# A change to a kernel

A Trainium2 kernel in Tile. Each change is traced through the code before it is run; then its result is given, and at the end why.

## The inputs

From the reference program:

~~~python
D_MODEL = 1024
BATCH = 1
SEQ = 1024
DEPTH = 1
HEAD_DIM = 64
SSM_WIDTH = 3 * D_MODEL // 8
FFT_WIDTH = D_MODEL // 4
ATT_WIDTH = D_MODEL - SSM_WIDTH - FFT_WIDTH
SSM_GROUP = 16
SSM_GROUPS = SSM_WIDTH // SSM_GROUP
SSM_STATE = 64
FFT_HEADS = FFT_WIDTH // HEAD_DIM
N_Q_HEADS = ATT_WIDTH // HEAD_DIM
N_KV_HEADS = 2
GQA_GROUP = N_Q_HEADS // N_KV_HEADS
KV_WIDTH = N_KV_HEADS * HEAD_DIM
IN_WIDTH = SSM_WIDTH + FFT_WIDTH + ATT_WIDTH + 2 * KV_WIDTH
WINDOW = 128
BLOCK = 128
KV_SPAN = 3 * BLOCK
D_FF = ((8 * D_MODEL // 3 + 255) // 256) * 256
DT_MIN = 1e-3
DT_MAX = 1e-1
RMS_EPS = 1e-6
NEG_INF = -1e30
N_ATT_HEADS = 8
ATT_HEAD_DIM = 64
ATT_WIDTH_2 = N_ATT_HEADS * ATT_HEAD_DIM
KV_LATENT = 128
IDX_HEADS = 4
IDX_DIM = 64
TOPK_MAX = 256
Q_BLOCK = 128
N_MLP_GROUPS = 8
MLP_GROUP_DIM = 64
MLP_WIDTH = N_MLP_GROUPS * MLP_GROUP_DIM
CHUNK = 128
MIX_WIDTH = ATT_WIDTH_2 + MLP_WIDTH
D_FF_2 = 2816
DEEPNORM_ALPHA = float((2 * DEPTH) ** 0.25)
LN_EPS = 1e-5
def setup_inputs(seed=0):
    out = dict(first_inputs(seed))
    for name, value in second_inputs(seed + 1).items():
        if name != "x":
            out[name + "_2"] = value
    return out
def setup_inputs(seed=0):
    import zlib
    import numpy as np
    out = dict(_drawn_inputs(seed))
    spreads = {}
    factors = {'lam_re': 6.665, 'kv_norm_g_2': 2.704}
    for name, (base, spread) in spreads.items():
        noise = np.random.default_rng([zlib.crc32(name.encode()), seed]).standard_normal(out[name].shape)
        drawn = base * np.exp(spread * noise) if base else spread * noise
        out[name] = __import__('jax').numpy.asarray(drawn.astype(out[name].dtype))
    for name, factor in factors.items():
        out[name] = (out[name] * factor).astype(out[name].dtype)
    return out
~~~

## The kernel

This version passes the check below. Parts that the changes do not touch are left out, as marked.

~~~python
from contextlib import ExitStack
import numpy as np
import concourse.bass as bass
import concourse.tile as tile
from concourse import mybir
F32 = mybir.dt.float32
F32R = mybir.dt.float32r
I32 = mybir.dt.int32
AF = mybir.ActivationFunctionType
OP = mybir.AluOpType
AX = mybir.AxisListType.X
S = 1024
D = 1024
KT = 8
NF = 22
FF = 2816
ALPHA = float(2.0 ** 0.25)
LN_EPS = 1e-5
RMS_EPS = 1e-6
class Kern:
    def __init__(self, tc, A, C, out, ctx):
        self.tc, self.nc, self.A, self.C, self.out = tc, tc.nc, A, C, out
        self.cst = ctx.enter_context(tc.tile_pool(name="cst", bufs=1))
        self.xt = ctx.enter_context(tc.tile_pool(name="xt", bufs=1))
        self.accp = ctx.enter_context(tc.tile_pool(name="accp", bufs=1))
# ... lines 26 to 29 left out
        self.xh = self.xt.tile([128, KT, S], F32R, name="xh")
        self.xl = self.xt.tile([128, KT, S], F32R, name="xl")
        self.acc = self.accp.tile([128, 8, 1024], F32, name="acc")
        self.ident = self.cst.tile([128, 128], F32, name="ident")
        self.nc.sync.dma_start(out=self.ident, in_=C["ident"])
    def bankA(self, shape, dt=F32):
        return self.psA.tile(shape, dt, name="bA", tag="bA")
    def bankB(self, shape, dt=F32):
        return self.psB.tile(shape, dt, name="bB", tag="bB")
    def copy(self, out, in_, scale=None):
        if scale is None:
            self.nc.scalar.activation(out=out, in_=in_, func=AF.Copy)
        else:
            self.nc.scalar.activation(out=out, in_=in_, func=AF.Copy, scale=scale)
    def tt(self, out, a, b, op):
        self.nc.vector.tensor_tensor(out=out, in0=a, in1=b, op=op)
    def ts(self, out, a, s1, op0, s2=None, op1=None):
        if op1 is None:
            self.nc.vector.tensor_scalar(out=out, in0=a, scalar1=s1, scalar2=None, op0=op0)
        else:
            self.nc.vector.tensor_scalar(out=out, in0=a, scalar1=s1, scalar2=s2, op0=op0, op1=op1)
    def stt(self, out, a, s, b, op0, op1):
        self.nc.vector.scalar_tensor_tensor(out=out, in0=a, scalar=s, in1=b, op0=op0, op1=op1)
    def split(self, hi, lo, src):
        self.copy(hi, src)
        self.tt(lo, src, hi.bitcast(F32), OP.subtract)
    def mm3(self, out, wh, wl, xh, xl, start, stop):
        mm = self.nc.tensor.matmul
        mm(out, lhsT=wh, rhs=xh, start=start, stop=False)
        mm(out, lhsT=wh, rhs=xl, start=False, stop=False)
        mm(out, lhsT=wl, rhs=xh, start=False, stop=stop)
    def acc_tile(self, t, n=None):
        a = self.acc[:, t, :]
        return a if n is None else a.rearrange("p (n d) -> p n d", n=n)
    def raw(self, shape):
        return self.wp.tile(list(shape), F32, name="wr", tag="wr", bufs=3)
    def load_cols(self, w, c0, n=256):
        r = self.raw([128, KT, n])
        self.nc.sync.dma_start(out=r, in_=w[:, c0:c0 + n].rearrange("(k p) c -> p k c", p=128))
        return r
    def load_rows(self, w, r0, n=2):
        r = self.raw([128, n, 1024])
        self.nc.sync.dma_start(out=r, in_=w[r0:r0 + n * 128, :].rearrange("(k p) c -> p k c", p=128))
        return r
    def wsplit(self, src, shape):
        h = self.wp.tile(list(shape), F32R, name="wh", tag="wh", bufs=4)
# ... lines 76 to 83 stand in the diff
        for _ in range(3):
            self.tt(t, y, v, OP.mult)
            self.tt(t, t, y, OP.mult)
# ... lines 87 to 96 stand in the diff
                ps = self.bankB([128, 512])
                for j in range(2):
                    (gh, gl), (h, l) = gs[j], ws[j]
                    nc.tensor.matmul(ps, lhsT=gh[:, tk], rhs=h[:, cols], start=j == 0, stop=False)
                    nc.tensor.matmul(ps, lhsT=gh[:, tk], rhs=l[:, cols], start=False, stop=False)
                    nc.tensor.matmul(ps, lhsT=gl[:, tk], rhs=h[:, cols], start=False, stop=j == 1)
                if first:
                    self.copy(acc[:, t, cols], ps)
                else:
# ... lines 106 to 187 stand in the diff
        self.ones = cst.tile([128, 128], F32, name="ones")
        nc.vector.memset(self.ones, 1.0)
        parts = [("c", 8), ("b_ada", 48), ("g_pre_mix", 8), ("g_pre_ffn", 8), ("ln1_g_2", 8), ("ln1_b_2", 8),
                 ("ln2_g_2", 8), ("ln2_b_2", 8), ("g_post_mix", 8), ("g_post_ffn", 8)]
        self.col_at, n = {}, 0
        self.cols = cst.tile([128, 120], F32, name="cols")
        with self.tc.tile_pool(name="sv", bufs=1) as pool:
            rows = pool.tile([120, 128], F32, name="rows")
            for name, m in parts:
                nc.scalar.dma_start(out=rows[n:n + m, :], in_=A[name][0].rearrange("(r p) -> r p", p=128))
# ... lines 198 to 200 left out
            nc.tensor.transpose(ps, rows, self.ident[:120, :120])
            self.copy(self.cols, ps)
    def col(self, name, k, n=1):
        at = self.col_at[name] + k
        return self.cols[:, at:at + n]
    def mod_part(self, j, pool):
        a = pool.tile([128, 1024], F32, name="modp", tag="modp", bufs=1)
        for k in range(0, KT, 2):
            r = self.raw([128, 2, 1024])
            self.nc.sync.dma_start(out=r, in_=self.A["w_ada"][0, k * 128:(k + 2) * 128, j * 1024:(j + 1) * 1024]
                                   .rearrange("(k p) c -> p k c", p=128))
            for i in range(2):
                cc = self.col("c", k + i)
                if k + i == 0:
                    self.ts(a, r[:, i, :], cc, OP.mult)
                else:
                    self.stt(a, r[:, i, :], cc, a, OP.mult, OP.add)
        return a
    def mod_cols(self, j, out, pool):
        a = self.mod_part(j, pool)
        ps = self.bankB([128, 8])
# ... lines 222 to 224 left out
        self.tt(out, ps, self.col("b_ada", 8 * j, 8), OP.add)
    def mod_rows(self, j, gain, pool):
        g = pool.tile([128, 8], F32, name="mcol", tag="mcol")
        self.mod_cols(j, g, pool)
        self.tt(g, g, self.col(gain, 0, 8), OP.mult)
        ps = self.bankB([8, 128])
# ... lines 231 to 236 left out
    def to_xt(self, xs, pair, xh, xl, pool, scale=None, bias=None, n=KT, at=0):
        nc = self.nc
        tk = slice(pair * 256, pair * 256 + 256)
        for k in range(0, n, 2):
            d = slice(at + k, at + k + 2)
            ps = self.bankB([128, 2, 256])
            for i in range(2):
                for t in range(2):
                    nc.tensor.transpose(ps[:, i, t * 128:(t + 1) * 128], xs[t][:, (k + i) * 128:(k + i + 1) * 128],
                                        self.ident)
            if scale is None:
# ... lines 248 to 256 stand in the diff
    def ssm_params(self, pool):
        nc, A, tc = self.nc, self.A, self.tc
        tt, ts, stt = self.tt, self.ts, self.stt
        N = 24
        self.Bb = pool.tile([128, 2, N, 16], F32, name="Bb")
        self.PW = pool.tile([128, 2, 9, N], F32, name="PW")
        self.BK = pool.tile([128, 2, 7, N], F32, name="BK")
        self.rho = pool.tile([128, N], F32, name="rho")
        self.Ct = pool.tile([128, 2, 12, 16], F32, name="Ct")
        self.dsk = pool.tile([32, 12, 16], F32, name="dsk")
        with tc.tile_pool(name="sp", bufs=1) as tp:
# ... lines 268 to 271 left out
            rows = tmp(shape=(N, 3, 128))
            ld = tmp(shape=(N, 2))
            nc.scalar.dma_start(out=rows[:, 0, :], in_=A["lam_re"][0].rearrange("d (g h) p -> (d g) (h p)", h=2))
            nc.scalar.dma_start(out=rows[:, 1, :], in_=A["lam_im"][0].rearrange("d (g h) p -> (d g) (h p)", h=2))
            nc.scalar.dma_start(out=ld, in_=A["log_dt"][0].rearrange("d (g h) -> (d g) h", h=2))
            nc.vector.tensor_copy(out=rows[:, 2, :].rearrange("n (h p) -> n h p", h=2),
                                  in_=ld[:, :, None].to_broadcast([N, 2, 64]))
            ps = self.bankB([128, 3, N])
            for i in range(3):
                nc.tensor.transpose(ps[:, i, :], rows[:, i, :], self.ident[:N, :N])
# ... lines 282 to 285 left out
            for i, nm in enumerate(("b_re", "b_im")):
                nc.scalar.dma_start(out=Braw[:, i], in_=A[nm][0].rearrange("d (g h) p c -> (h p) (d g) c", h=2))
            Crow = tmp(shape=(96, 2, 2, 128))
            for i, nm in enumerate(("c_re", "c_im")):
# ... lines 290 to 292 left out
            for h in range(2):
                nc.scalar.dma_start(out=self.dsk[h * 16:h * 16 + 16], in_=A["d_skip"].rearrange(
                    "o (g h c) -> o h g c", h=2, c=16)[:, h].to_broadcast([16, 12, 16]))
            m16 = tmp(shape=(32, 16))
            nc.scalar.dma_start(out=m16, in_=self.C["m16"])
            tt(self.dsk, self.dsk, m16[:, None, :].to_broadcast([32, 12, 16]), OP.mult)
# ... lines 299 to 304 left out
            def exp(out, x):
# ... lines 306 to 310 left out
                stt(r, k, -0.693359375, r, OP.mult, OP.add)
                stt(r, k, 2.12194440054690583e-4, r, OP.mult, OP.add)
                ts(p, r, 1.0 / 5040, OP.mult)
                for c in (1.0 / 720, 1.0 / 120, 1.0 / 24, 1.0 / 6, 0.5, 1.0):
                    stt(p, p, c, r, OP.add, OP.mult)
# ... lines 316 to 326 left out
            t, n, r, r2, sn, cs, b0, b1, q0 = (tmp() for _ in range(9))
# ... lines 328 to 330 left out
            stt(r, n, -1.5703125, th, OP.mult, OP.add)
            stt(r, n, -4.837512969970703e-4, r, OP.mult, OP.add)
            stt(r, n, -7.54978995489188e-8, r, OP.mult, OP.add)
            tt(r2, r, r, OP.mult)
            ts(sn, r2, 2.7557313707070068e-06, OP.mult)
            for c in (-0.00019841269841201856, 0.008333333333331650, -0.16666666666666666):
                stt(sn, sn, c, r2, OP.add, OP.mult)
            stt(sn, sn, 1.0, r, OP.add, OP.mult)
            ts(cs, r2, 2.48015872888517045e-05, OP.mult)
            for c in (-0.00138888888873056412, 0.0416666666666666019, -0.5):
                stt(cs, cs, c, r2, OP.add, OP.mult)
# ... lines 342 to 411 left out
    def ssm_weights(self, b, pool, E):
        nc = self.nc
        q0 = 4 * b
        def tt(o, a, c, op):
            E.tensor_tensor(out=o, in0=a, in1=c, op=op)
# ... lines 417 to 422 left out
        uv = pool.tile([128, 2, 8, 64], F32, name="suv", tag="tmp")
        u, v = uv[:, 0], uv[:, 1]
        ri_t = pool.tile([128, 2112], F32, name="prep", tag="RI")
        w2 = ri_t[:, 0:576].rearrange("p (q e c) -> p q e c", q=4, e=9)
# ... lines 427 to 503 left out
    def ssm_u(self, b, ps, pool):
        nc = self.nc
        up = pool.tile([128, 8, 128], F32, name="up", tag="up")
# ... lines 507 to 511 left out
        nc, tt = self.nc, self.tt
# ... lines 513 to 577 left out
        ps = self.bankA([128, 8, 128])
# ... lines 579 to 595 left out
    def fft_weights(self, pool, sc):
        nc, C = self.nc, self.C
        cw = pool.tile([128, 2, 2, 128], F32, name="cw")
# ... lines 599 to 603 left out
        ps = self.bankB([128, 2, 2, 64])
# ... lines 605 to 612 left out
        nc, C, tt = self.nc, self.C, self.tt
# ... lines 614 to 638 left out
        ps = self.bankB([1, 256])
# ... lines 640 to 659 left out
    def window(self, qT, kz, v, ch, cl, pool):
        nc, A, C = self.nc, self.A, self.C
# ... lines 662 to 667 left out
        for n in range(8):
            kb = [m for m in (n - 1, n, n + 1) if 0 <= m < 8]
            W = 128 * len(kb)
            off = (kb[0] - n + 1) * 128
            P = [self.wp.tile([128, 2, 384], F32, name="P", tag=tg, bufs=4) for tg in ("wh", "wl", "wh")]
            st = pool.tile([128, 5, 6], F32, name="st", tag="st", bufs=2)
            for h in range(6):
# ... lines 675 to 678 left out
                bias = ba[:, h, off:off + W] if h < 5 else bb[:, off:off + W]
# ... lines 680 to 707 left out
    def proj(self, unit, xh, xl):
        h, l = unit
        ps = self.bankA([128, 2, 512])
        for half in range(2):
            c = slice(half * 512, half * 512 + 512)
            for k in range(KT):
                self.mm3(ps[:, half, :], h[:, k, :], l[:, k, :], xh[:, k, c], xl[:, k, c], k == 0, k == KT - 1)
        return ps
    def flat(self, ps):
        return ps.rearrange("p a n -> p (a n)")
    def mixer1(self):
        tc, nc, A, C, cst = self.tc, self.nc, self.A, self.C, self.cst
        xh, xl = self.xh, self.xl
        p1 = tc.tile_pool(name="p1", bufs=1)
        with p1 as pp:
            gs = cst.tile([128, 8], F32, name="gs_m")
            sh = cst.tile([128, 8], F32, name="sh_m")
            xs = []
            with tc.tile_pool(name="n1", bufs=1) as pool:
                for t in range(8):
                    a = self.acc_tile(t)
                    nc.sync.dma_start(out=a, in_=A["x"][0, t * 128:(t + 1) * 128, :])
                    xs.append(a)
                self.mod_cols(0, sh, pool)
                self.mod_cols(1, gs, pool)
                self.stt(gs, gs, 1.0, self.col("g_pre_mix", 0, 8), OP.add, OP.mult)
                self.first_norm(xs, range(8), pool)
                for pair in range(4):
                    self.to_xt(xs[2 * pair:2 * pair + 2], pair, xh, xl, pool, gs, sh)
            self.ssm_params(pp)
            w = A["w_in"][0]
            def unit(r, j):
                return self.wsplit(r[:, :, j * 128:(j + 1) * 128], [128, KT, 128])
# ... lines 741 to 745 left out
            with tc.tile_pool(name="ssm", bufs=1) as pool:
                Ud = []
                r = self.load_cols(w, 0)
                Ud.append(self.ssm_u(0, self.proj(unit(r, 0), xh, xl), pool))
                Ud.append(self.ssm_u(1, self.proj(unit(r, 1), xh, xl), pool))
                r = self.load_cols(w, 256)
                Ud.append(self.ssm_u(2, self.proj(unit(r, 0), xh, xl), pool))
                W = self.ssm_weights(0, pool, nc.vector)
                self.ssm_scan(0, Ud[0], W, pool, yT[0])
                self.copy(fT[0], self.flat(self.proj(unit(r, 1), xh, xl)))
                r = self.load_cols(w, 512, 128)
                self.copy(fT[1], self.flat(self.proj(unit(r, 0), xh, xl)))
                r = self.load_cols(w, 1024)
                ps = self.flat(self.proj(unit(r, 0), xh, xl))
                for i in range(2):
                    a, z = slice(i * 64, i * 64 + 64), slice(64 - i * 64, 128 - i * 64)
                    self.copy(kz[i][a], ps[a])
                    nc.gpsimd.memset(kz[i][z], 0.0)
                ps = self.flat(self.proj(unit(r, 1), xh, xl))
                vt = pool.tile([128, 1024], F32, name="vt", tag="up")
                self.copy(vt, ps)
                ps = self.bankA([128, 8, 128])
# ... lines 768 to 770 left out
                ra, rb = self.load_cols(w, 640, 192), self.load_cols(w, 832, 192)
                for j in range(3):
                    h = self.wp.tile([128, KT, 128], F32R, name="wh", tag="wh", bufs=4)
                    l = self.wp.tile([128, KT, 128], F32R, name="wl", tag="wl", bufs=4)
                    for i, rr in enumerate((ra, rb)):
                        c = slice(i * 64, i * 64 + 64)
                        self.split(h[:, :, c], l[:, :, c], rr[:, :, j * 64:j * 64 + 64])
                    self.copy(qT[j], self.flat(self.proj((h, l), xh, xl)), scale=0.125)
                ch, cl = xh, xl
                yT[1] = None
                with tc.tile_pool(name="fft", bufs=1) as fp:
                    sc = self.raw([128, 1668])
                    cw = self.fft_weights(fp, sc)
                    self.fft(fT, cw, ch, cl, sc)
                for b in (1, 2):
                    yT[b] = self.acc_tile(4 + b)
                    W = self.ssm_weights(b, pool, nc.vector)
                    self.ssm_scan(b, Ud[b], W, pool, yT[b])
            with tc.tile_pool(name="att", bufs=1) as pool:
                self.window(qT, kz, v, ch, cl, pool)
                self.ssm_glu(yT, ch, cl, pool)
    def first_norm(self, xs, ts_, pool, n=4):
        ts_ = list(ts_)
        for a in range(0, len(ts_), n):
            g = ts_[a:a + n]
            ss = pool.tile([128, len(g)], F32, name="ss", tag="ss", bufs=2)
            for i, t in enumerate(g):
                junk = self.bankA([128, 1024])
                self.sumsq(ss[:, i:i + 1], xs[t], junk)
            self.ts(ss, ss, 1.0 / D, OP.mult, RMS_EPS, OP.add)
# ... lines 801 to 807 stand in the diff
        self.ts(ss, ss, 1.0 / D, OP.mult, RMS_EPS, OP.add)
        r = self.rsqrt(pool, ss, 1, tag)
        self.stt(junk, y, r[:, 0:1], gt, OP.mult, OP.mult)
        self.tt(out, junk, x, OP.add)
    def mixer1_out(self):
        tc, nc, A = self.tc, self.nc, self.A
        ch, cl = self.xh, self.xl
        w = A["w_out"][0]
        self.x1d = self.dram.tile([S, D], F32, name="x1d")
        with tc.tile_pool(name="wo", bufs=1) as pool:
            gs = self.cst.tile([128, 8], F32, name="gs_f")
            sh = self.cst.tile([128, 8], F32, name="sh_f")
            with tc.tile_pool(name="md", bufs=1) as mp:
                row = self.mod_rows(2, "g_post_mix", mp)
                self.mod_cols(3, sh, mp)
                self.mod_cols(4, gs, mp)
                self.stt(gs, gs, 1.0, self.col("g_pre_ffn", 0, 8), OP.add, OP.mult)
            W = []
            for k in range(0, KT, 2):
                r = self.raw([128, 2, 1024])
# ... lines 828 to 835 left out
                for i in range(2):
                    if k + i < 4:
                        W.append(self.wsplit(r[:, i, :], [128, 1024]))
                    else:
                        h = pool.tile([128, 1024], F32R, name=f"oh{k + i}")
                        l = pool.tile([128, 1024], F32R, name=f"ol{k + i}")
                        self.split(h, l, r[:, i, :])
                        W.append((h, l))
            gt = self.raw([128, 1024])
            nc.gpsimd.dma_start(out=gt, in_=row.to_broadcast([128, 1024]))
            xs = []
            for t in range(8):
                x = self.acc_tile(t)
                nc.sync.dma_start(out=x, in_=A["x"][0, t * 128:(t + 1) * 128, :])
                tk = slice(t * 128, (t + 1) * 128)
                ps = self.bankA([128, 2, 512])
                for half in range(2):
                    c = slice(half * 512, half * 512 + 512)
                    for i, k in enumerate((3, 4, 5, 6, 7, 0, 1, 2)):
                        h, l = W[k]
                        nc.tensor.matmul(ps[:, half, :], lhsT=ch[:, k, tk], rhs=h[:, c], start=i == 0, stop=False)
                        nc.tensor.matmul(ps[:, half, :], lhsT=ch[:, k, tk], rhs=l[:, c], start=False, stop=False)
                        nc.tensor.matmul(ps[:, half, :], lhsT=cl[:, k, tk], rhs=h[:, c], start=False, stop=i == 7)
                self.residual(self.flat(ps), gt, x, x, pool, "r1", 2)
                nc.gpsimd.dma_start(out=self.x1d[tk, :], in_=x)
                xs.append(x)
                if t % 2:
                    self.first_norm2(xs[t - 1:t + 1], pool)
                    self.to_xt(xs[t - 1:t + 1], t // 2, ch, cl, pool, gs, sh)
    def first_norm2(self, xs, pool):
        ss = pool.tile([128, len(xs)], F32, name="ss2", tag="ss2", bufs=2)
        for i, x in enumerate(xs):
            junk = self.t4(pool, 2)
            self.sumsq(ss[:, i:i + 1], x, junk)
        self.ts(ss, ss, 1.0 / D, OP.mult, RMS_EPS, OP.add)
        r = self.rsqrt(pool, ss, len(xs), "fn2")
        for i, x in enumerate(xs):
            self.ts(x, x, r[:, i:i + 1], OP.mult)
    def ffn1(self):
        tc, nc, A = self.tc, self.nc, self.A
        xh, xl, acc = self.xh, self.xl, self.acc
        wu = A["w_up"][0]
        with tc.tile_pool(name="ffc", bufs=1) as pool:
            cw = pool.tile([128, 176], F32, name="cw")
            rows = pool.tile([88, 2, 128], F32, name="cwr")
            for i in range(4):
                src = A["conv_w"][0, i] if i < 3 else A["conv_b"][0]
                nc.scalar.dma_start(out=rows[(i % 2) * 44:(i % 2) * 44 + 44, i // 2, :],
                                    in_=src.rearrange("(r p) -> r p", p=128))
            ps = self.bankB([128, 2, 88])
# ... lines 886 to 910 stand in the diff
                if t == 0:
# ... lines 912 to 918 stand in the diff
                pair.append(x)
# ... lines 920 to 926 stand in the diff
        w = A["w_in_2"][0]
        tt, ts, stt, copy = self.tt, self.ts, self.stt, self.copy
        off = {}
        n = 0
        for b in range(2, 8):
            off[b] = n
            n += (b + 1) * 128
        with tc.tile_pool(name="p2", bufs=1) as p2:
            cc = self.raw([128, 2048])
            cn, cT = cc[:, :1024].rearrange("p (t c) -> p t c", t=8), cc[:, 1024:]
# ... lines 937 to 939 left out
            with tc.tile_pool(name="p3", bufs=1) as p3:
# ... lines 941 to 943 left out
                t4 = [p3.tile([128, 1024], F32, name=f"q{i}", tag=f"q{i}") for i in range(4)]
                r = self.load_cols(w, 896, 68)
                h = self.wp.tile([128, KT, 128], F32R, name="wh", tag="wh", bufs=4)
                l = self.wp.tile([128, KT, 128], F32R, name="wl", tag="wl", bufs=4)
                nc.gpsimd.memset(h[:, :, 68:].bitcast(F32), 0.0)
                nc.gpsimd.memset(l[:, :, 68:].bitcast(F32), 0.0)
                self.split(h[:, :, :68], l[:, :, :68], r)
                kw = self.acc_tile(7)
                copy(kw, self.flat(self.proj((h, l), xh, xl)))
                kz = [t4[2], t4[3]]
# ... lines 954 to 957 left out
                ps = self.bankA([128, 8, 128])
                for t in range(8):
                    nc.tensor.transpose(ps[:, t, :], kw[:, t * 128:(t + 1) * 128], ident)
                copy(wi, ps[:, :, 64:68], scale=0.5)
                r = self.load_cols(w, 640, 256)
                for j in range(2):
                    copy(t4[j], self.flat(self.proj(self.wsplit(r[:, :, j * 128:(j + 1) * 128], [128, KT, 128]),
                                                    xh, xl)))
                for b in range(2, 8):
                    W = (b + 1) * 128
                    s = sc[:, off[b]:off[b] + W]
                    for hd in range(4):
                        ps = self.bankA([128, 1024])
                        for a in range(0, W, 512):
                            e = min(W, a + 512)
                            nc.tensor.matmul(ps[:, a:e], lhsT=t4[hd // 2][:, b * 128:(b + 1) * 128],
                                             rhs=kz[hd % 2][:, a:e], start=True, stop=True)
                        rl = p3.tile([128, 1024], F32, name="rl", tag="rl", bufs=2)
                        nc.scalar.activation(out=rl[:, :W], in_=ps[:, :W], func=AF.Relu, scale=0.125)
                        if hd == 0:
                            ts(s, rl[:, :W], wi[:, b, 0:1], OP.mult)
                        else:
                            stt(s, rl[:, :W], wi[:, b, hd:hd + 1], s, OP.mult, OP.add)
                r = self.load_cols(w, 512, 128)
                ct = self.acc_tile(6)
                copy(ct, self.flat(self.proj(self.wsplit(r, [128, KT, 128]), xh, xl)))
                ps = self.bankA([128, 8, 128])
# ... lines 985 to 987 left out
                nc.gpsimd.dma_start(out=kvg, in_=A["kv_norm_g_2"].to_broadcast([128, 128]))
# ... lines 989 to 993 left out
                ts(ss, ss, 1.0 / 128, OP.mult, LN_EPS, OP.add)
                rr = self.rsqrt(p2, ss, 8, "c")
                tt(cn, cn, rr[:, :, None].to_broadcast([128, 8, 128]), OP.mult)
                tt(cn, cn, kvg[:, None, :].to_broadcast([128, 8, 128]), OP.mult)
                ps = self.bankA([128, 8, 128])
# ... lines 999 to 1002 left out
                for q in range(4):
                    r = self.load_cols(w, 964 + 256 * q, 256)
                    ws = [self.wsplit(r[:, 4 * i:4 * i + 4, :], [128, 4, 256]) for i in range(2)]
                    for t in range(8):
                        tk = slice(t * 128, (t + 1) * 128)
                        ps = self.bankB([128, 256])
                        for k in range(KT):
                            hh, ll = ws[k // 4][0][:, k % 4, :], ws[k // 4][1][:, k % 4, :]
                            self.mm3(ps, xh[:, k, tk], xl[:, k, tk], hh, ll, k == 0, k == KT - 1)
                        nc.scalar.activation(out=acc[:, t, q * 256:(q + 1) * 256], in_=ps, func=AF.Gelu_apprx_tanh)
                for j2 in range(2):
                    r = self.load_cols(w, 256 * j2, 256)
                    for j in range(2):
                        copy(t4[2 * j2 + j], self.flat(self.proj(self.wsplit(
# ... lines 1017 to 1037 left out
    def topk(self, sc, off, caus, pool):
        nc = self.nc
        tt, ts, stt = self.tt, self.ts, self.stt
# ... lines 1041 to 1043 left out
        keep = caus[:, 2, :]
# ... lines 1045 to 1082 left out
        one = self.ones[:, 0:1]
        for i, b in enumerate(B):
            W = (b + 1) * 128
# ... lines 1086 to 1093 left out
    def gmlp(self, pool):
        nc, A, C, acc = self.nc, self.A, self.C, self.acc
# ... lines 1096 to 1106 left out
        ps = self.bankA([128, 8, 128])
        for i in range(8):
            nc.tensor.transpose(ps[:, i, :], wr[:, i, :], self.ident)
        self.tt(wsT, ps, tri[:, None, :].to_broadcast([128, 8, 128]), OP.mult)
        bs = pool.tile([128, 8], F32, name="bs")
        ps = self.bankB([128, 8])
        nc.tensor.transpose(ps, br, self.ident[:8, :8])
        self.copy(bs, ps)
        mv = pool.tile([128, 8, 2], F32, name="gmv")
        for t in range(8):
            st = pool.tile([128, 6], F32, name="gst", tag="gst", bufs=2)
            nc.vector.bn_stats(out=st, in_=acc[:, t, 512:])
            nc.vector.bn_aggr(out=mv[:, t, :], in_=st)
        v = pool.tile([128, 8], F32, name="gv")
        self.ts(v, mv[:, :, 1], LN_EPS, OP.add)
        r = self.rsqrt(pool, v, 8, "g")
        for t in range(8):
            x = acc[:, t, 512:]
            self.ts(x, x, mv[:, t, 0:1], OP.subtract, r[:, t:t + 1], OP.mult)
            nc.gpsimd.tensor_tensor(out=x, in0=x, in1=g, op=OP.mult)
            nc.gpsimd.tensor_tensor(out=x, in0=x, in1=b, op=OP.add)
        for i in range(8):
            ps = self.bankB([128, 8, 64])
            c = slice(i * 64, i * 64 + 64)
            for t in range(8):
                nc.tensor.matmul(ps[:, t, :], lhsT=wsT[:, i, :], rhs=acc[:, t, 512 + i * 64:576 + i * 64],
                                 start=True, stop=True)
            self.stt(acc[:, :, c], ps, bs[:, i:i + 1], acc[:, :, c], OP.add, OP.mult)
        for p in range(4):
            self.to_xt([acc[:, 2 * p, :], acc[:, 2 * p + 1, :]], p, self.xh, self.xl, None, n=4, at=4)
    def sparse(self, sc, off, caus, cn, cT, wuv, pool):
        nc, acc, xh, xl = self.nc, self.acc, self.xh, self.xl
        for b in range(8):
            W = (b + 1) * 128
            tk = slice(b * 128, (b + 1) * 128)
            po = self.bankB([128, 4, 128])
            for hh in range(2):
                P = [self.wp.tile([128, 1024], F32, name="P", tag=("wh", "wl")[hd % 2], bufs=4) for hd in range(4)]
                st = pool.tile([128, 4, 4], F32, name="sst", tag="sst", bufs=2)
                for i in range(4):
                    hd = 4 * hh + i
                    ps = self.bankA([128, 1024])
                    for a in range(0, W, 512):
                        e = min(W, a + 512)
                        nc.tensor.matmul(ps[:, a:e], lhsT=acc[:, hd, tk], rhs=cT[:, a:e], start=True, stop=True)
                    if b < 2:
                        bias = caus[:, 1 - b:2, :].rearrange("p a b -> p (a b)")
                    else:
                        bias = sc[:, off[b]:off[b] + W]
                    nc.vector.tensor_tensor_reduce(out=P[i][:, :W], in0=ps[:, :W], in1=bias, scale=1.0,
                                                   scalar=-3.0e38, op0=OP.add, op1=OP.max,
                                                   accum_out=st[:, 0, i:i + 1])
                self.ts(st[:, 1, :], st[:, 0, :], -1.0, OP.mult)
                for i in range(4):
                    p = P[i][:, :W]
                    nc.scalar.activation(out=p, in_=p, func=AF.Exp, bias=st[:, 1, i:i + 1],
                                         accum_out=st[:, 2, i:i + 1])
                nc.vector.reciprocal(out=st[:, 3, :], in_=st[:, 2, :])
                for i in range(4):
                    p = P[i][:, :W]
                    self.ts(p, p, st[:, 3, i:i + 1], OP.mult)
# ... lines 1168 to 1178 left out
                for i in range(4):
                    hd = 4 * hh + i
                    r = slice((hd % 2) * 64, (hd % 2) * 64 + 64)
                    nc.tensor.matmul(po[r, hd // 2, :], lhsT=wuv[:, hd, :], rhs=ol[:, i, :], start=True, stop=True)
            self.split(xh[:, 0:4, tk], xl[:, 0:4, tk], po)
    def mixer2_out(self):
        tc, nc, A = self.tc, self.nc, self.A
        xh, xl, acc = self.xh, self.xl, self.acc
        w = A["w_out_2"][0]
        with tc.tile_pool(name="wo2", bufs=1) as pool:
            W = []
            for k in range(0, KT, 2):
                r = self.load_rows(w, k * 128)
                for i in range(2):
                    if k + i < 4:
                        W.append(self.wsplit(r[:, i, :], [128, 1024]))
                    else:
                        h = pool.tile([128, 1024], F32R, name=f"oh{k + i}")
# ... lines 1197 to 1203 stand in the diff
                ps = self.bankA([128, 2, 512])
                for half in range(2):
                    c = slice(half * 512, half * 512 + 512)
                    for k in range(KT):
                        h, l = W[k]
# ... lines 1209 to 1215 stand in the diff
        self.small_vectors()
        self.mixer1()
# ... lines 1218 to 1227 stand in the diff
    ang = 2 * np.pi * ((i[:, None] * i[None, :]) % 1024) / 1024
    h = np.arange(64)
    ah = 2 * np.pi * ((h[:, None] * h[None, :]) % 64) / 64
    dfth = np.zeros((128, 2, 128))
    for a, fn in enumerate((np.cos, np.sin)):
        for b in range(2):
            dfth[b * 64:b * 64 + 64, a, b * 64:b * 64 + 64] = fn(ah) / 256
    alt = np.ones((128, 516))
    alt[:, :512] = (-1.0) ** i
    alt[:, 512:514] = ((-1.0) ** np.arange(128))[:, None]
# ... lines 1238 to 1255 left out
_INS = [
    "x", "c", "w_ada", "b_ada", "g_pre_mix", "g_post_mix", "g_pre_ffn", "g_post_ffn", "w_in", "lam_re", "lam_im",
    "log_dt", "b_re", "b_im", "c_re", "c_im", "d_skip", "w_glu", "w_fft", "sink", "w_out", "w_up", "conv_w", "conv_b",
    "w_down", "ffn1_w1_2", "ffn1_w3_2", "ffn1_w2_2", "ln1_g_2", "ln1_b_2", "w_in_2", "kv_norm_g_2", "w_uk_2",
    "w_uv_2", "gmlp_ln_g_2", "gmlp_ln_b_2", "gmlp_ws_2", "gmlp_bs_2", "w_out_2", "ln2_g_2", "ln2_b_2", "ffn2_w1_2",
    "ffn2_w3_2", "ffn2_w2_2", "ln3_g_2", "ln3_b_2",
]
def kernel(**inputs):
# ... lines 1264 to 1268 left out
    A = {n: nc.dram_tensor("in_" + n, a.shape, F32, kind="ExternalInput").ap() for n, a in arrays.items()}
    C = {n: nc.dram_tensor("const_" + n, a.shape, F32, kind="ExternalInput").ap() for n, a in consts.items()}
# ... lines 1271 to 1278 left out
~~~

## The check

Each version is built for the chip and then run in the instruction-level simulator with its race detector on. The run must end, and the outputs must be finite and agree with the reference within bounds. A version can fail by a data race, a semaphore race, a deadlock, NaN or inf, wrong values, a read of memory that it has not written, or a refusal by the build. The simulator fills memory that was never written with NaN and refuses most reads of bytes that still belong to an earlier tile. Tile gives a tile its slot at its first write; tiles of one tag take their slots in the order in which the code first writes them, while other ready work may be reordered; a deadlock over slots is found when the kernel is built.

## Change 1, to the kernel above

~~~diff
--- before.py
+++ after.py
@@ -76,8 +76,9 @@
         l = self.wp.tile(list(shape), F32R, name="wl", tag="wl", bufs=4)
         self.split(h, l, src)
         return h, l
-    def rsqrt(self, pool, v, n, tag):
-        y = pool.tile([128, n], F32, name="rs_y", tag=tag + "y", bufs=2)
+    def rsqrt(self, pool, v, n, tag, y=None):
+        if y is None:
+            y = pool.tile([128, n], F32, name="rs_y", tag=tag + "y", bufs=2)
         t = pool.tile([128, n], F32, name="rs_t", tag=tag + "t", bufs=2)
         self.ts(t.bitcast(I32), v.bitcast(I32), 1, OP.logical_shift_right)
         self.ts(y.bitcast(I32), t.bitcast(I32), -1.0, OP.mult, float(0x5f3759df), OP.add)
@@ -87,10 +88,9 @@
             self.ts(t, t, -0.5, OP.mult, 1.5, OP.add)
             self.tt(y, y, t, OP.mult)
         return y
-    def down(self, f0, gs, raw, first, after):
+    def down(self, gs, ws, first, after, tiles=range(8)):
         nc, acc = self.nc, self.acc
-        ws = [self.wsplit(raw[:, j, :], [128, 1024]) for j in range(2)]
-        for t in range(8):
+        for t in tiles:
             tk = slice(t * 128, (t + 1) * 128)
             for half in range(2):
                 cols = slice(half * 512, half * 512 + 512)
@@ -106,82 +106,106 @@
                     self.tt(acc[:, t, cols], acc[:, t, cols], ps, OP.add)
             if after:
                 after(t)
-    def ffn(self, up, loads, w2, first, after):
+    def ffn(self, up, loads, w2, first, after, cut, early=None):
+        def w2s(rd):
+            return [self.wsplit(rd[:, j, :], [128, 1024]) for j in range(2)]
         pend = None
         for f in range(0, NF, 2):
             r = loads(f)
             rd = self.load_rows(w2, f * 128)
-            g0 = up(f, *r)
+            u0 = up(f, *r)
+            for step in u0[1]:
+                step()
             if pend:
-                self.down(*pend, first and pend[0] == 0, None)
-            g1 = up(f + 1, *r)
-            pend = (f, (g0, g1), rd)
-        self.down(*pend, False, after)
+                self.down(pend[0], w2s(pend[1]), first and f == 2, None)
+            elif early:
+                early()
+            u1 = up(f + 1, *r)
+            gs = (u0[0], u1[0])
+            if f + 2 < NF:
+                for step in u1[1]:
+                    step()
+            else:
+                ws = None
+                for step, tiles in zip(u1[1], (range(cut), range(cut, 8))):
+                    step()
+                    ws = ws or w2s(rd)
+                    self.down(gs, ws, False, after, tiles)
+            pend = (gs, rd)
     def gparts(self, pool):
         return (pool.tile([128, S], F32R, name="gh", tag="gh", bufs=3),
                 pool.tile([128, S], F32R, name="gl", tag="gl", bufs=3))
     def t4(self, pool, bufs):
         return pool.tile([128, 1024], F32, name="t4", tag="t4", bufs=bufs)
-    def swiglu(self, w1, w3, w2, ln, last, keep=2.0 * ALPHA, spill=None):
+    def swiglu(self, w1, w3, w2, ln, last, spill=None, early=None):
         tc, nc = self.tc, self.nc
         xh, xl = self.xh, self.xl
         with tc.tile_pool(name="ff", bufs=1) as pool:
             def up(f, r1, r3):
                 j = f % 2
-                u1 = self.wsplit(r1[:, :, j * 128:(j + 1) * 128], [128, KT, 128])
-                u3 = self.wsplit(r3[:, :, j * 128:(j + 1) * 128], [128, KT, 128])
+                us = []
                 gh, gl = self.gparts(pool)
-                for half in range(2):
+                def step(half):
+                    if not us:
+                        us.extend(self.wsplit(r[:, :, j * 128:(j + 1) * 128], [128, KT, 128]) for r in (r1, r3))
                     cols = slice(half * 512, half * 512 + 512)
                     ps = self.bankA([128, 2, 512])
-                    for i, (h, l) in enumerate((u1, u3)):
+                    for i, (h, l) in enumerate(us):
                         for k in range(KT):
                             self.mm3(ps[:, i, :], h[:, k, :], l[:, k, :], xh[:, k, cols], xl[:, k, cols],
                                      k == 0, k == KT - 1)
-                    g = self.t4(pool, 4)
+                    g = self.t4(pool, 5)
                     nc.scalar.activation(out=g[:, :512], in_=ps[:, 0, :], func=AF.Silu)
                     self.tt(g[:, 512:], g[:, :512], ps[:, 1, :], OP.mult)
                     self.split(gh[:, cols], gl[:, cols], g[:, 512:])
-                return gh, gl
-            tail = self.ln_tail(pool, ln, 4.0 * LN_EPS, last, keep, spill)
-            self.ffn(up, lambda f: (self.load_cols(w1, f * 128), self.load_cols(w3, f * 128)), w2, False, tail)
-    def ln_tail(self, pool, ln, eps, last, keep=2.0 * ALPHA, spill=None):
+                return (gh, gl), (lambda: step(0), lambda: step(1))
+            tail = self.ln_tail(pool, ln, 4.0 * LN_EPS, last)
+            self.ffn(up, lambda f: (self.load_cols(w1, f * 128), self.load_cols(w3, f * 128)), w2, False, tail, 4,
+                     early)
+            if spill is not None:
+                for t in range(8):
+                    nc.gpsimd.dma_start(out=spill[t * 128:(t + 1) * 128, :], in_=self.acc[:, t, :])
+    def ln_rows(self, ln, scale=1.0):
+        rows = self.raw([128, 2, 1024])
+        for i in range(2):
+            self.nc.gpsimd.dma_start(out=rows[:, i, :], in_=self.A[ln[i]].to_broadcast([128, 1024]))
+        if scale != 1.0:
+            self.copy(rows, rows, scale=scale)
+        return rows[:, 0, :], rows[:, 1, :]
+    def ln_apply(self, out, t, g, b):
+        z = self.acc[:, t, :]
+        self.stt(out, z, self.mv[:, t, 0:1], g, OP.subtract, OP.mult)
+        self.stt(out, out, self.rstd[:, t:t + 1], b, OP.mult, OP.add)
+    def ln_tail(self, pool, ln, eps, last, bufs=5):
         nc, acc = self.nc, self.acc
         gb = []
+        self.mv = self.cst.tile([128, 8, 2], F32, name="mv", tag="mv", bufs=2)
+        self.rstd = self.cst.tile([128, 8], F32, name="rstd", tag="rstd", bufs=2)
+        mv, rstd = self.mv, self.rstd
         def after(t):
+            st = pool.tile([128, 2, 6], F32, name="bst", tag="bst", bufs=2)
+            for h in range(2):
+                nc.vector.bn_stats(out=st[:, h, :], in_=acc[:, t, h * 512:h * 512 + 512])
+            nc.vector.bn_aggr(out=mv[:, t, :], in_=st.rearrange("p a b -> p (a b)"))
             if t % 2 == 0:
                 return
-            if not gb:
-                rows = self.raw([128, 2, 1024])
-                for i in range(2):
-                    nc.gpsimd.dma_start(out=rows[:, i, :], in_=self.A[ln[i]].to_broadcast([128, 1024]))
-                if not last and keep != 1.0:
-                    self.copy(rows, rows, scale=keep)
-                gb.append(rows)
-            g, b = gb[0][:, 0, :], gb[0][:, 1, :]
-            mv = pool.tile([128, 2, 2], F32, name="mv", tag="mv", bufs=2)
-            for i in range(2):
-                st = pool.tile([128, 2, 6], F32, name="bst", tag="bst", bufs=2)
-                for h in range(2):
-                    nc.vector.bn_stats(out=st[:, h, :], in_=acc[:, t - 1 + i, h * 512:h * 512 + 512])
-                nc.vector.bn_aggr(out=mv[:, i, :], in_=st.rearrange("p a b -> p (a b)"))
+            if last and not gb:
+                gb.extend(self.ln_rows(ln))
             v = pool.tile([128, 2], F32, name="lnv", tag="lnv", bufs=2)
-            self.ts(v, mv[:, :, 1], eps, OP.add)
-            r = self.rsqrt(pool, v, 2, "ln")
+            self.ts(v, mv[:, t - 1:t + 1, 1], eps, OP.add)
+            self.rsqrt(pool, v, 2, "ln", rstd[:, t - 1:t + 1])
+            if last:
+                for i in (t - 1, t):
+                    o = self.t4(pool, bufs)
+                    self.ln_apply(o, i, *gb)
+                    nc.sync.dma_start(out=self.out[0, i * 128:(i + 1) * 128, :], in_=o)
+                return
             xs = []
-            for i in range(2):
-                x = self.t4(pool, 4)
-                self.ts(x, acc[:, t - 1 + i, :], mv[:, i, 0:1], OP.subtract, r[:, i:i + 1], OP.mult)
+            for i in (t - 1, t):
+                x = self.t4(pool, bufs)
+                self.ts(x, acc[:, i, :], mv[:, i, 0:1], OP.subtract, rstd[:, i:i + 1], OP.mult)
                 xs.append(x)
-            if not last:
-                self.to_xt(xs, t // 2, self.xh, self.xl, pool, self.col(ln[0], 0, 8), self.col(ln[1], 0, 8))
-            for i in range(2):
-                o = acc[:, t - 1 + i, :]
-                nc.gpsimd.tensor_tensor(out=o, in0=xs[i], in1=g, op=OP.mult)
-                nc.gpsimd.tensor_tensor(out=o, in0=o, in1=b, op=OP.add)
-                dst = self.out[0] if last else spill
-                if dst is not None:
-                    nc.sync.dma_start(out=dst[(t - 1 + i) * 128:(t + i) * 128, :], in_=o)
+            self.to_xt(xs, t // 2, self.xh, self.xl, pool, self.col(ln[0], 0, 8), self.col(ln[1], 0, 8))
         return after
     def small_vectors(self):
         nc, A, cst = self.nc, self.A, self.cst
@@ -248,9 +272,9 @@
                 self.split(xh[:, d, tk], xl[:, d, tk], ps)
             else:
                 hf = pool.tile([128, 2, 256], F32, name="hf", tag="hf", bufs=2)
-                for i in range(2):
-                    nc.scalar.activation(out=hf[:, i, :], in_=ps[:, i, :], func=AF.Identity,
-                                         scale=scale[:, k + i:k + i + 1], bias=bias[:, k + i:k + i + 1])
+                nc.scalar.activation(out=hf[:, 0, :], in_=ps[:, 0, :], func=AF.Identity, scale=scale[:, k:k + 1],
+                                     bias=bias[:, k:k + 1])
+                self.ts(hf[:, 1, :], ps[:, 1, :], scale[:, k + 1:k + 2], OP.mult, bias[:, k + 1:k + 2], OP.add)
                 self.split(xh[:, d, tk], xl[:, d, tk], hf)
     def sumsq(self, out, x, junk):
         self.nc.scalar.activation(out=junk, in_=x, func=AF.Square, accum_out=out)
@@ -801,7 +825,7 @@
             r = self.rsqrt(pool, ss, len(g), "fn")
             for i, t in enumerate(g):
                 self.ts(xs[t], xs[t], r[:, i:i + 1], OP.mult)
-    def residual(self, y, gt, x, out, pool, tag, bufs=4):
+    def residual(self, y, gt, x, out, pool, tag, bufs=5):
         ss = pool.tile([128, 1], F32, name="rss", tag=tag + "s", bufs=2)
         junk = self.t4(pool, bufs)
         self.sumsq(ss, y, junk)
@@ -886,25 +910,52 @@
             for i in range(2):
                 nc.tensor.transpose(ps[:, i, :], rows[:, i, :], self.ident[:88, :88])
             self.copy(cw, ps.rearrange("p a b -> p (a b)"))
-            def conv(ps, j):
-                ps = self.flat(ps)
-                u = self.t4(pool, 4)
-                nc.scalar.activation(out=u, in_=ps, func=AF.Identity, scale=cw[:, 44 + j:45 + j],
+            def conv(u, ps, j, a, e):
+                nc.scalar.activation(out=u[:, a:e], in_=ps[:, a:e], func=AF.Identity, scale=cw[:, 44 + j:45 + j],
                                      bias=cw[:, 132 + j:133 + j])
-                self.stt(u[:, 1:], ps[:, :1023], cw[:, j:j + 1], u[:, 1:], OP.mult, OP.add)
-                self.stt(u[:, :1023], ps[:, 1:], cw[:, 88 + j:89 + j], u[:, :1023], OP.mult, OP.add)
-                return u
+                b = max(a, 1)
+                self.stt(u[:, b:e], ps[:, b - 1:e - 1], cw[:, j:j + 1], u[:, b:e], OP.mult, OP.add)
+                self.stt(u[:, b - 1:e - 1], ps[:, b:e], cw[:, 88 + j:89 + j], u[:, b - 1:e - 1], OP.mult, OP.add)
             def up(f, rg, rv):
                 j = (f % 2) * 128
-                ug = self.wsplit(rg[:, :, j:j + 128], [128, KT, 128])
-                uv = self.wsplit(rv[:, :, j:j + 128], [128, KT, 128])
-                g = conv(self.proj(ug, xh, xl), f)
-                nc.scalar.activation(out=g, in_=g, func=AF.Gelu_apprx_tanh)
-                v = conv(self.proj(uv, xh, xl), NF + f)
-                self.tt(g, g, v, OP.mult)
                 gh, gl = self.gparts(pool)
-                self.split(gh, gl, g)
-                return gh, gl
+                us, ps, uv = [], [], []
+                def mm(i, half):
+                    c = slice(half * 512, half * 512 + 512)
+                    h, l = us[i]
+                    for k in range(KT):
+                        self.mm3(ps[i][:, half, :], h[:, k, :], l[:, k, :], xh[:, k, c], xl[:, k, c], k == 0,
+                                 k == KT - 1)
+                def glu(a, e):
+                    g, v = uv
+                    nc.scalar.activation(out=g[:, a:e], in_=g[:, a:e], func=AF.Gelu_apprx_tanh)
+                    self.tt(g[:, a:e], g[:, a:e], v[:, a:e], OP.mult)
+                    self.split(gh[:, a:e], gl[:, a:e], g[:, a:e])
+                def begin():
+                    us.extend(self.wsplit(r[:, :, j:j + 128], [128, KT, 128]) for r in (rg, rv))
+                def whole():
+                    begin()
+                    for i, c in enumerate((f, NF + f)):
+                        ps.append(self.bankA([128, 2, 512]))
+                        mm(i, 0)
+                        mm(i, 1)
+                        uv.append(self.t4(pool, 5))
+                        conv(uv[i], self.flat(ps[i]), c, 0, 1024)
+                    glu(0, 1024)
+                def one():
+                    begin()
+                    for i, c in enumerate((f, NF + f)):
+                        ps.append(self.bankA([128, 2, 512]))
+                        mm(i, 0)
+                        uv.append(self.t4(pool, 5))
+                        conv(uv[i], self.flat(ps[i]), c, 0, 512)
+                    glu(0, 384)
+                def two():
+                    for i, c in enumerate((f, NF + f)):
+                        mm(i, 1)
+                        conv(uv[i], self.flat(ps[i]), c, 512, 1024)
+                    glu(384, 1024)
+                return (gh, gl), ((one, two) if f == NF - 1 else (whole,))
             gt = []
             pair = []
             def tail(t):
@@ -912,7 +963,7 @@
                     row = self.mod_rows(5, "g_post_ffn", pool)
                     gt.append(self.raw([128, 1024]))
                     nc.gpsimd.dma_start(out=gt[0], in_=row.to_broadcast([128, 1024]))
-                x = self.t4(pool, 4)
+                x = self.t4(pool, 5)
                 nc.gpsimd.dma_start(out=x, in_=self.x1d[t * 128:(t + 1) * 128, :])
                 self.residual(acc[:, t, :], gt[0], x, x, pool, "r2")
                 self.copy(acc[:, t, :], x, scale=2.0 * ALPHA)
@@ -920,7 +971,7 @@
                 if t % 2:
                     self.to_xt(pair[-2:], t // 2, xh, xl, pool)
             self.ffn(up, lambda f: (self.load_cols(wu, f * 128), self.load_cols(wu, FF + f * 128)), A["w_down"][0],
-                     True, tail)
+                     True, tail, 3)
     def mixer2(self):
         tc, nc, A, C = self.tc, self.nc, self.A, self.C
         xh, xl, acc, ident = self.xh, self.xl, self.acc, self.ident
@@ -1197,7 +1248,9 @@
                         l = pool.tile([128, 1024], F32R, name=f"ol{k + i}")
                         self.split(h, l, r[:, i, :])
                         W.append((h, l))
-            tail = self.ln_tail(pool, ("ln2_g_2", "ln2_b_2"), LN_EPS, False)
+            mv, rstd = self.mv, self.rstd
+            g1, b1 = self.ln_rows(("ln1_g_2", "ln1_b_2"), ALPHA)
+            tail = self.ln_tail(pool, ("ln2_g_2", "ln2_b_2"), LN_EPS, False, 4)
             for t in range(8):
                 tk = slice(t * 128, (t + 1) * 128)
                 nc.sync.dma_start(out=acc[:, t, :], in_=self.x2d[tk, :])
@@ -1209,7 +1262,10 @@
                         nc.tensor.matmul(ps[:, half, :], lhsT=xh[:, k, tk], rhs=h[:, c], start=k == 0, stop=False)
                         nc.tensor.matmul(ps[:, half, :], lhsT=xh[:, k, tk], rhs=l[:, c], start=False, stop=False)
                         nc.tensor.matmul(ps[:, half, :], lhsT=xl[:, k, tk], rhs=h[:, c], start=False, stop=k == 7)
-                self.tt(acc[:, t, :], acc[:, t, :], self.flat(ps), OP.add)
+                z = acc[:, t, :]
+                self.stt(z, z, mv[:, t, 0:1], g1, OP.subtract, OP.mult)
+                self.stt(z, z, rstd[:, t:t + 1], b1, OP.mult, OP.add)
+                self.tt(z, z, self.flat(ps), OP.add)
                 tail(t)
     def run(self):
         A = self.A
@@ -1218,10 +1274,15 @@
         self.mixer1_out()
         self.ffn1()
         self.x2d = self.dram.tile([S, D], F32, name="x2d")
-        self.swiglu(A["ffn1_w1_2"][0], A["ffn1_w3_2"][0], A["ffn1_w2_2"][0], ("ln1_g_2", "ln1_b_2"), False, ALPHA,
-                    self.x2d)
+        self.swiglu(A["ffn1_w1_2"][0], A["ffn1_w3_2"][0], A["ffn1_w2_2"][0], ("ln1_g_2", "ln1_b_2"), False,
+                    spill=self.x2d)
         self.mixer2()
-        self.swiglu(A["ffn2_w1_2"][0], A["ffn2_w3_2"][0], A["ffn2_w2_2"][0], ("ln3_g_2", "ln3_b_2"), True)
+        def early():
+            g, b = self.ln_rows(("ln2_g_2", "ln2_b_2"), 2.0 * ALPHA)
+            for t in range(8):
+                self.ln_apply(self.acc[:, t, :], t, g, b)
+        self.swiglu(A["ffn2_w1_2"][0], A["ffn2_w3_2"][0], A["ffn2_w2_2"][0], ("ln3_g_2", "ln3_b_2"), True,
+                    early=early)
 def constants():
     f = np.float32
     i = np.arange(512)
~~~

### Trace

1. Hunks in order.
 - `rsqrt`: optional destination `y`.
 - `down`: takes split weights and a tile range.
 - `ffn`: `up` returns parts and steps; `early` runs in the first trip; the last odd unit is split at `cut`.
 - `swiglu`: `t4` 4→5 slots, steps per half, `spill` written at the end by gpsimd DMA.
 - `ln_rows`, `ln_apply`: new; `wr` slots, `self.mv`, `self.rstd`.
 - `ln_tail`: `mv` and `rstd` move to `cst` (tags of two slots); normalized rows no longer go to `acc` here.
 - `to_xt`: the second half of each pair goes to VectorE.
 - `residual`, `ffn1`: `t4` 5; `conv` by column range; `one`/`two` for f = 21.
 - `mixer2_out`: applies ln1 late, from saved `mv, rstd`.
 - `run`: `early` applies ln2 in the second `swiglu`.

2. `ffn` trips. f=0: `r` takes two `wr` slots, `rd` the third, u0 runs, `pend` is None, u1 runs, `pend=(gs, rd0)`. f=2: u0 runs, then `down(pend[0], ..., first and f == 2, None)`, which is the first accumulation, so `first` copies into `acc`. f=20: u0, then `down` of unit pair 18/19, then `f + 2 < NF` is 22 < 22, false, so the `zip` pairs two steps with `range(cut)` and `range(cut, 8)`. All eight tiles are covered once, with `after`. Counts agree with NF = 22.

3. Does splitting ffn1's last unit lose conv columns? `one`: a=0, e=512, b=1: columns 1..511 take ps 0..510, columns 0..510 take ps 1..511. `two`: a=512, b=512: columns 512..1023 take ps 511..1022, columns 511..1022 take ps 512..1023. Column 511 gets its right neighbour only in `two`, and `glu(0, 384)` stops well before it; `glu(384, 1024)` comes after. `cut` 3 reads columns 0..383 of `gh`, `gl`. For the swiglu, cut 4 reads 0..511, what `step(0)` wrote. Every column is complete before it is used.

4. Slots of `t4` in ffn1's last trip: g and v stay live over tiles 0..2. Then x0, junk0, x1 make five; junk1 waits for junk0, freed by its residual, which needs nothing later. x0 and x1 go after `to_xt` at t=1, then x2 and its junk fit. g and v end in `two`. No cycle. The PSUM pools' counts are in left-out lines 26 to 29; `one` needs two `bankA` tiles open, and the previous `bankA` code does not show the count, so that stays undecided.

5. `to_xt`: `self.ts(hf[:, 1, :], ps[:, 1, :], scale col, mult, bias col, add)` has one PSUM tensor and two F32 [128,1] scalars. The Trainium skill permits one PSUM tensor input on VectorE and wants two pointer scalars of one dtype; both hold. ScalarE reads the other half of the same bank, and that skill reports a collision for such a pair at one time, but Tile serializes two engines on one bank within a tensor.

6. First `swiglu`: `ln_tail` makes mv#1 and rstd#1, and `after(t)` writes `mv[:, t, :]` for each t, `rsqrt` fills `rstd[:, t-1:t+1]` at odd t. `acc` keeps raw z, spilled to `x2d` after the loop. In `mixer2_out`, `mv, rstd = self.mv, self.rstd` binds mv#1 before `ln_tail` replaces the attribute by mv#2. Then `z - mean`, times g1, times rstd, plus b1 gives ln1 times ALPHA, with `x2d` read back. The saved names are the ones written.

7. `mixer2_out`'s tail writes mv#2 and rstd#2 for t = 0..7, and `xh`, `xl` get the normalized values. `acc` still holds un-normalized z, so something must apply ln2 to `acc` before the second swiglu's first `down`; that is `early`.

8. Which statistics does `early` read? Its body calls `self.ln_apply(self.acc[:, t, :], t, g, b)`, and `ln_apply` uses `self.mv[:, t, 0:1]` and `self.rstd[:, t:t + 1]`, looked up when called. In `swiglu` the order is `tail = self.ln_tail(pool, ln, 4.0 * LN_EPS, last)` and then `self.ffn(..., early)`. `ln_tail` itself, not its inner `after`, executes `self.mv = self.cst.tile(...)` and `self.rstd = self.cst.tile(...)`. So when `ffn` reaches `elif early: early()` at f=0, the attributes are mv#3 and rstd#3.

9. Who writes mv#3 before then? The only writer is `nc.vector.bn_aggr(out=mv[:, t, :], ...)` inside `after`, and `after` is passed only to the last trip, f=20. rstd#3 is written only by `rsqrt` there. Unlike `mixer2_out`, `early` saved no reference. Hence at t=0 the first `stt` reads mv#3 with no write to it anywhere earlier in the code, and the second reads rstd#3 likewise. No schedule helps: the read precedes the write in program order, so the later write must wait for the read.

10. What lies there: tag `mv` has two slots, #1 and #2 used them, and #3 has received none by its first write. The slot it could take is #1's, holding ln1's statistics that belong to an earlier tile. Either the tile has no written bytes or they belong to another; both are a read of unwritten or foreign memory.

11. `early` and slots: its `ln_rows` is a fourth `wr` tile while r1, r3, rd0 are held, and r1 is freed only by u1, written later in code. u1 uses `wh`, `wl`, `bankA`, `t4` and the parts, none of which waits for `early`, and ready work may be reordered, so u1's splits can free r1. A cycle does not follow from the lines.

12. Weighing: the certain fault is in step 9, independent of timing; the undecided PSUM count in step 4 and the slot pressure in step 11 are only possible. The forecast is that the version stops on a read of the never-written third `mv` tile. Had the read been let through, NaN or wrong ln2 values would follow, and a refusal of the slotless tile at build is the other lesser chance.

Verdict before the run: it reads memory that it has not written, or goes out of bounds (chance of passing: 4 in 100).

### Result

The version read memory that it had not written, or went out of bounds.

~~~text
RuntimeError: Attempt to read data for sbuf tensor mv_17091 (id: 1267) accessed memory that's potentially conflicting with
  - mv_8569 (line 182, 
~~~

## Trying a fix

Steps 8 to 10 found this fault: `mv_17091` is most likely the third `mv` tile, read by `early`, and `mv_8569` the first, whose slot it shares. The number 182, where the message is cut, belongs to `mv_8569`; counted in the failing version, it is the `self.mv` line of `ln_tail`.

~~~diff
--- before.py
+++ after.py
@@ -173,8 +173,8 @@
             self.copy(rows, rows, scale=scale)
         return rows[:, 0, :], rows[:, 1, :]
-    def ln_apply(self, out, t, g, b):
+    def ln_apply(self, out, t, g, b, mv, rstd):
         z = self.acc[:, t, :]
-        self.stt(out, z, self.mv[:, t, 0:1], g, OP.subtract, OP.mult)
-        self.stt(out, out, self.rstd[:, t:t + 1], b, OP.mult, OP.add)
+        self.stt(out, z, mv[:, t, 0:1], g, OP.subtract, OP.mult)
+        self.stt(out, out, rstd[:, t:t + 1], b, OP.mult, OP.add)
     def ln_tail(self, pool, ln, eps, last, bufs=5):
         nc, acc = self.nc, self.acc
@@ -198,5 +198,5 @@
                 for i in (t - 1, t):
                     o = self.t4(pool, bufs)
-                    self.ln_apply(o, i, *gb)
+                    self.ln_apply(o, i, *gb, mv, rstd)
                     nc.sync.dma_start(out=self.out[0, i * 128:(i + 1) * 128, :], in_=o)
                 return
@@ -1278,8 +1278,9 @@
                     spill=self.x2d)
         self.mixer2()
+        mv, rstd = self.mv, self.rstd
         def early():
             g, b = self.ln_rows(("ln2_g_2", "ln2_b_2"), 2.0 * ALPHA)
             for t in range(8):
-                self.ln_apply(self.acc[:, t, :], t, g, b)
+                self.ln_apply(self.acc[:, t, :], t, g, b, mv, rstd)
         self.swiglu(A["ffn2_w1_2"][0], A["ffn2_w3_2"][0], A["ffn2_w2_2"][0], ("ln3_g_2", "ln3_b_2"), True,
                     early=early)
~~~

`run` now binds the second `mv` and `rstd` after `mixer2`, before `ln_tail` makes the third pair, and `early` reads those written statistics. The last tail passes its own pair. Two slots suffice: the third pair's first write comes after the last read of the first. No tile or byte is added. What remains is a fault hidden behind this one, such as the `wr` pressure of step 11 or a value beyond its bound; both look unlikely. Chance of passing: 88 in 100.

The patched version passed the check.

The run confirms that reading the second `mv`/`rstd` pair removes the refused read and that no fault hid behind it; the patched version was not run on a chip. The patch cures the fault and gives up no overlap and no part of the change. That `mixer2` has called `mixer2_out` by then rests on left-out lines. Taking the pair at the end of `mixer2_out` would serve too. Both argument changes were tested only together.

## Why change 1 failed

The deciding rule is the check's: most reads of unwritten bytes or of bytes that belong to an earlier tile are refused, and this `stt` read of `mv` was. That the wrong pair was read follows from the code, since an attribute is looked up at the call.

Before the change, `after` made `mv` per call and scaled `acc` at once, so no statistic outlived its call.

Without that refusal the read would likely apply ln1's statistics to ln2's rows, giving wrong values (not run).

The trace in hindsight. The forecast was right, and steps 8 and 9 decided it. Step 10 left open whether the bytes were unwritten or another tile's; the message points to another tile's, and that the slot was the first pair's remains likely. Step 4's PSUM count rested on left-out lines, and step 11's fourth `wr` tile was a doubt. The failing version built and ran as far as this read, and a deadlock over slots is found when the kernel is built, so neither stopped the build; the patched version then passed the whole check.

To carry over. When a change defers use of per-call tiles through attributes of a shared object, check at each call of the deferred closure which tile the attribute names then, and whether a constructor has rebound it to one not yet written.
